# A change to a kernel

A Trainium2 kernel in Tile. Each change is traced through the code before it is run; then its result is given, and at the end why.

## The inputs

From the reference program:

~~~python
D_MODEL = 1024
BATCH = 1
SEQ = 1024
DEPTH = 1
N_MIXERS = 2
EPS = 1e-6
GDN_QK_HEADS = 8
GDN_V_HEADS = 16
GDN_HEAD_DIM = 128
GDN_CONV = 4
GDN_CHUNK = 64
GDN_QK_W = GDN_QK_HEADS * GDN_HEAD_DIM
GDN_V_W = GDN_V_HEADS * GDN_HEAD_DIM
GDN_CONV_W = 2 * GDN_QK_W + GDN_V_W
GDN_IN = GDN_CONV_W + GDN_V_W + 2 * GDN_V_HEADS
NSA_HEADS = 16
NSA_GROUPS = 4
NSA_HPG = NSA_HEADS // NSA_GROUPS
NSA_HEAD_DIM = 64
NSA_CMP_LEN = 32
NSA_CMP_STRIDE = 16
NSA_SLC_LEN = 64
NSA_TOP_K = 8
NSA_WINDOW = 512
NSA_QBLOCK = 128
NSA_Q_W = NSA_HEADS * NSA_HEAD_DIM
NSA_KV_W = NSA_GROUPS * NSA_HEAD_DIM
NSA_IN = 2 * NSA_Q_W + 6 * NSA_KV_W + 3 * NSA_HEADS
REL_BUCKETS = 32
REL_MAX_DIST = 128
NEG_INF = -1e30
N_HEADS_A = 4
HEAD_DIM_A = 64
W_A = N_HEADS_A * 2 * HEAD_DIM_A
N_HEADS_B = 4
HEAD_DIM_B = D_MODEL // 8
W_B = N_HEADS_B * HEAD_DIM_B
CONV_W = 4
Q_BLOCK = 128
MLSTM_CHUNK = 64
N_IN = 4 * W_A + 5 * W_B + 2 * N_HEADS_B + 2 * D_MODEL
_drawn_inputs = setup_inputs
def setup_inputs(seed=0):
    out = dict(first_inputs(seed))
    for name, value in second_inputs(seed + 1).items():
        if name != "x":
            out[name + "_2"] = value
    return out
def setup_inputs(seed=0):
    import zlib
    import numpy as np
    out = dict(_drawn_inputs(seed))
    spreads = {}
    factors = {'ada_b': 3.06}
    for name, (base, spread) in spreads.items():
        noise = np.random.default_rng([zlib.crc32(name.encode()), seed]).standard_normal(out[name].shape)
        drawn = base * np.exp(spread * noise) if base else spread * noise
        out[name] = jnp.asarray(drawn.astype(out[name].dtype))
    for name, factor in factors.items():
        out[name] = (out[name] * factor).astype(out[name].dtype)
    return out
~~~

## The kernel

This version passes the check below. Parts that the changes do not touch are left out, as marked.

~~~python
from collections import deque
from contextlib import ExitStack
import concourse.bass as bass
import concourse.tile as tile
from concourse import mybir
F32 = mybir.dt.float32
F32R = mybir.dt.float32r
AF = mybir.ActivationFunctionType
OP = mybir.AluOpType
PSUM = bass.MemoryType.PSUM
DRAM = bass.MemoryType.DRAM
T = 1024
D = 1024
# ... lines 14 to 16 left out
KD = D // 128
NCH = T // 128
def ap_of(a, offset, dims):
    return bass.AP(tensor=a.tensor, offset=a.offset + offset, ap=dims)
class Job:
    def __init__(self):
        self.done = self.ready = False
        self.out = None
class Pace:
# ... lines 26 to 29 left out
        self.slots, self.seen, self.count = {}, {}, {}
# ... lines 31 to 50 left out
    def ready(self, eng, boxes, write):
# ... lines 52 to 86 left out
    def cost(self, eng, op, outs, ins, args):
        n = 1
        for _, c in outs[0].ap[1:]:
# ... lines 90 to 106 left out
        if eng == "scalar":
            f = args.get("func", None)
# ... lines 109 to 117 left out
    def plan(self, eng, args, kw):
# ... lines 119 to 121 left out
        if kw.get("accum_out") is not None:
            outs.append(kw["accum_out"])
            ins = [a for a in ins if a is not outs[1]]
        box = lambda x: [b for b in map(self.box, x) if b]
        bo, bi = box(outs), box(ins)
        psum = box([a for a in ins if bass.MemoryType.PSUM in str(a.space)])
        return outs, ins, bo, bi, max(self.ready(eng, bo + psum, True), self.ready(eng, bi, False))
    def issue(self, eng, op, args, kw, plan):
        outs, ins, bo, bi, ready = plan
        start = max(self.t[eng], ready)
        if op == "dma_start":
            n = 4
            for _, c in outs[0].ap:
# ... lines 135 to 138 left out
        else:
# ... lines 140 to 144 left out
            if shared:
                self.port[eng].append((start, end))
        src = "dma" if op == "dma_start" else eng
        self.note(src, bo, end, True)
        self.note(src, bi, end, False)
        return start, end
class Engine:
    def __init__(self, net, name, eng):
        self.net, self.name, self.eng = net, name, eng
    def __getattr__(self, op):
        f = getattr(self.eng, op)
        def run(*args, **kw):
            net, pace = self.net, self.net.pace
            plan = pace.plan(None if self.name == "sync" else self.name, args, kw)
            if net.auto:
                start = max(plan[-1], pace.t[self.name]) if BUSY else plan[-1]
                slack = SLACK[self.name] + (net.es if self.name != "tensor" else 0)
                while start > pace.t["tensor"] + slack and net.fill():
# ... lines 163 to 187 left out
class Work:
    def __init__(self, net, slack):
        self.q, self.net, self.slack = deque(), net, slack
    def extend(self, items):
        for f, eng, *cond in items:
# ... lines 193 to 195 left out
            self.q.append((f, eng, *cond, *[None] * (2 - len(cond))))
    def due(self, force):
        f, eng, after, stage = self.q[0]
        if stage and stage not in self.net.past:
# ... lines 200 to 206 left out
        ap = after and after()
        return ap is None or pace.there(ap) <= (max(t, pace.t[eng]) if self is self.net.hot else t)
    def run(self, force=False):
        n = 0
        while self.q and self.due(force):
# ... lines 212 to 216 left out
    def flush(self):
        while self.q:
            self.q.popleft()[0]()
class Net:
    def __init__(self, ctx, tc, ins, out):
# ... lines 222 to 227 left out
        self.hp = pool(name="acts", bufs=16)
        self.wp = pool(name="weights", bufs=3)
        self.dp = pool(name="scratch", bufs=1, space=DRAM)
        self.pp = pool(name="pproj", bufs=2, space=PSUM)
        self.gp = pool(name="psmall", bufs=2, space=PSUM)
        self.gs = pool(name="pscan", bufs=2, space=PSUM)
        self.queue = deque()
        self.cur = self.parked = None
        self.hot, self.cold, self.side, self.lazy = (Work(self, x) for x in SLK)
# ... lines 237 to 242 stand in the diff
    def ps(self, name="g"):
        return self.gp.tile([128, 512], F32, name=name, tag="g")
    def pss(self, name):
        return self.gs.tile([128, 512], F32, name=name, tag="s")
    def act_slot(self, name):
        return self.hp.tile([128, 1024], F32R, name=name, tag="H")
    def big(self, tag):
        return self.sp.tile([128, 1024], F32, name=tag, tag=tag, bufs=2)
    def const(self, shape, name, dt=F32):
        return self.cp.tile(shape, dt, name=name)
    def split_lo(self, lo, full, hi, eng=None):
        if eng is None:
            t = self.pace.t
            eng = self.nc.gpsimd if t["gpsimd"] + self.pen < max(t["vector"], t["tensor"]) else self.nc.vector
        eng.tensor_tensor(lo, full, hi.bitcast(F32), OP.subtract)
    def step(self):
# ... lines 259 to 263 left out
        for job in (self.parked, self.cur):
            if job is None:
                continue
            try:
                if (next(job.gen) == "blocked" and job is self.cur and self.parked is None and self.queue
                        and ("scan", 0) not in self.past):
# ... lines 270 to 284 left out
    def defer(self):
        auto, self.auto = self.auto, False
        n = sum(w.run() for w in self.order)
# ... lines 288 to 295 left out
    def pump(self, main):
        for n in main:
            if not self.auto:
                for _ in range(n or 0):
                    self.step()
    def wait(self, job):
        n = self.n
        while not job.ready:
# ... lines 304 to 306 left out
    def drain(self, work):
        while work.q:
            self.step()
        return ()
    def need(self, job):
        while not job.done:
            self.step()
        if not job.ready:
            self.hot.flush()
    def wspec(self, w, row0, col0, m, n, stride):
        spec = dict(w=w, row0=row0, col0=col0, m=m, n=n, stride=stride, idx=len(self.wseq), ahead=2)
# ... lines 318 to 324 stand in the diff
            s["raw"] = raw[:, :n * m].rearrange("p (k c) -> p k c", c=m)
# ... lines 326 to 332 stand in the diff
            if s["m"] == 32:
                s["pair"] = t[:, :64 * s["n"]].rearrange("p (k x c) -> p k x c", x=2, c=32)
                self.nc.scalar.copy(s["pair"][:, :, 0], s["raw"])
                return
# ... lines 337 to 343 stand in the diff
                s["lo"] = s["pair"][:, :, 1]
                self.split_lo(s["lo"], s["raw"], s["pair"][:, :, 0])
                return
            s["lo"] = self.wp.tile([128, 512], F32R, name="wlo", tag="wlo")[:, :s["n"] * s["m"]]
            self.split_lo(s["lo"], s["raw"].rearrange("p k c -> p (k c)"), s["hi"])
    def wget(self, spec):
        i = spec["idx"]
        self.wlo(i)
        n = spec["ahead"]
        for d in range(n):
            self.whi(i + d + 1)
        for d in range(n, n + 2):
            self.wload(i + d + 1)
        if "pair" in spec:
            return [spec["pair"][:, k].rearrange("p x c -> p (x c)") for k in range(spec["n"])]
        v = [spec[x].rearrange("p (k c) -> p k c", c=spec["m"]) for x in ("hi", "lo")]
        return [(v[0][:, k], v[1][:, k]) for k in range(spec["n"])]
    def wnext(self, spec):
        for d in range(spec["ahead"]):
            self.wlo(spec["idx"] + d + 1)
    def mm3(self, out, wt, mv, start, stop):
        nc = self.nc
        nc.tensor.matmul(out, wt[0], mv[0], start=start, stop=False)
        nc.tensor.matmul(out, wt[0], mv[1], start=False, stop=False)
        nc.tensor.matmul(out, wt[1], mv[0], start=False, stop=stop)
    def product(self, w, col0, m, stride, acts, evac, halves=(0, 1), hook=None, after=None,
                pairs=None):
        job = Job()
        nk = w.shape[-2] // 128
        specs = [self.wspec(w, q * 128, col0, m, min(4, nk - q), stride) for q in range(0, nk, 4)]
        def gen():
            a = acts()
            yield from self.hold(job)
            ps = self.pp.tile([128, 1024], F32, name="proj", tag="pp")
            order = pairs or [(k, h) for k in range(nk) for h in halves]
            for n, (k, h) in enumerate(order):
                s = specs[k // 4]
                if "wt" not in s:
                    s["wt"] = self.wget(s)
                while len(a) <= k or a[k][h] is None or not self.there(a[k][h][1], False):
                    yield "later"
                self.mm3(ps[:m, h * 512:h * 512 + 512], s["wt"][k % 4], a[k][h], k == 0, k == nk - 1)
                if k % 4 == 0 and h == halves[-1]:
                    self.wnext(s)
                if n + 1 < len(order):
                    yield
                if hook and h == halves[-1]:
                    hook(k)
            while after and after not in self.past:
                yield "blocked"
            self.evacuate(evac(ps, job), ps, job)
        job.gen = gen()
        return job
    def hold(self, job):
        while len(self.held) > 1 and not self.held[0].ready:
            yield
        self.held = [*self.held[-1:], job]
    def narrow(self, w, col0, stride, acts, evac, pairs, psum=None, weights=None):
        job = Job()
        specs = [] if weights else [self.wspec(w, q * 128, col0, 32, 4, stride) for q in (0, 4)]
        def gen():
            a = acts()
            if psum:
                ps = psum()
            else:
                yield from self.hold(job)
                p = self.pp.tile([128, 1024], F32, name="proj", tag="pp")
                ps = [p[:, :512], p[:, 512:]]
            for k, h in pairs:
# ... lines 413 to 416 left out
                while len(a) <= k or a[k][h] is None or not self.there(a[k][h][1], False):
                    yield "later"
                for v in range(2):
                    self.nc.tensor.matmul(ps[h][:64], wt, a[k][h][v], start=k == 0 and v == 0, stop=k == KD - 1 and v == 1)
# ... lines 421 to 424 left out
            self.evacuate(evac(ps, job), ps[1], job)
        job.gen = gen()
        return job
    def evacuate(self, items, ps, job):
        self.hot.extend((*x, lambda: ps) for x in items)
        self.hot.extend([(lambda: setattr(job, "ready", True), 0)])
    def together(self, *jobs):
        todo = list(jobs)
        while todo:
            for j in tuple(todo):
                try:
                    r = next(j.gen)
# ... lines 437 to 444 left out
    def consts(self):
# ... lines 446 to 448 left out
        def rows(key, *parts):
            t = self.sp.tile([128, 128], F32, name=key, tag="softplus", bufs=3)
            n = 0
            for name, ap in parts:
                m = ap.shape[0]
                nc.sync.dma_start(t[n:n + m, :], ap)
                self.col[name] = (key, n, m)
                n += m
            self.rows[key] = t, n
        def late():
# ... lines 459 to 461 left out
            nc.sync.dma_start(self.prm[:, 0], ap_of(i["gdn_dt_bias"], 0, [[0, 128], [1, HV]]))
            nc.sync.dma_start(self.prm[:, 1], ap_of(i["gdn_a_log"], 0, [[0, 128], [1, HV]]))
# ... lines 464 to 481 left out
        self.cond = self.const([128, KD], "cond")
        nc.scalar.activation(self.cond, self.ones[:, :KD], AF.Silu)
# ... lines 484 to 496 left out
    def columns(self, *keys):
        for key in keys:
            src, m = self.rows[key]
# ... lines 500 to 502 left out
    def p(self, name, k=None):
        key, n, m = self.col[name]
# ... lines 505 to 512 left out
    def modulated(self):
        nc, i = self.nc, self.i
        tiles = {}
# ... lines 516 to 580 left out
        def hidden(k, half):
            if half == 0:
                self.hid_t[k] = self.act_slot("hid_hi"), self.act_slot("hid_lo")
            hi, lo = self.hid_t[k]
# ... lines 585 to 594 left out
        pair = self.sp.tile([128, KD, 2, 32], F32R, name="ba_w", tag="Vl", bufs=1)
# ... lines 596 to 615 left out
        w, sums = {}, {}
# ... lines 617 to 623 left out
        def product(ct, k0):
            if k0 == 0:
                sums[ct] = self.sp.tile([128, 128], F32, name="adga", tag="adgs", bufs=4)
            for k in range(4):
                c = cond[:, k0 + k:k0 + k + 1]
                if k0 + k:
                    nc.vector.scalar_tensor_tensor(sums[ct], w[0][:, k], c, sums[ct], op0=OP.mult, op1=OP.add)
                else:
                    nc.vector.tensor_scalar(sums[ct], w[0][:, k], c, None, op0=OP.mult)
            self.lent = False
        def add(c0):
            p = self.ps()
            for q in range(4):
                nc.tensor.matmul(p[:, q:q + 1], sums[c0 + q], self.ones[:, 0:1], start=True, stop=True)
            m = slice(16 + c0, 20 + c0)
            nc.vector.tensor_tensor(self.mod[:, m], p[:, :4], self.p("ada_b")[:, m], OP.add)
        def item(f, *a):
            return lambda: f(*a)
        for ct in range(KD):
# ... lines 643 to 744 left out
    def chan(self, col0, ct, alloc, after, pairs=None):
        def evac(ps, job):
            job.out = alloc()
            return self.conv_items(job.out, ps, lambda t: self.convw[:, t * 32 + ct:t * 32 + ct + 1])
        return self.product(self.i["gdn_w_in"], col0, 128, 6176, lambda: self.hid, evac,
                            after=after if after[1] >= 0 else None, pairs=pairs)
# ... lines 751 to 758 left out
    def job_z(self, h, pairs=None):
        j = h // 2
        def evac(ps, job):
            job.out = self.big("z") if j % 2 == 0 else self.sp.tile([128, 1024], F32, name="z", tag="v", bufs=4)
            return [(lambda: self.nc.scalar.activation(job.out, ps, AF.Silu), 0.6)]
        def hook(k):
# ... lines 765 to 767 left out
        return self.product(self.i["gdn_w_in"], 4096 + h * 128, 128, 6176, lambda: self.hid, evac, hook=hook,
                            after=(("v", j - 1) if j % 2 else ("finish", j - 2)) if j else None, pairs=pairs)
    def decay_rows(self, gt):
        nc = self.nc
        gdram = self.dp.tile([128, 128], F32, name="gdram")
        nc.sync.dma_start(gdram, gt)
        raw = self.sp.tile([128, 512], F32, name="graw", tag="ktok", bufs=2)
# ... lines 775 to 796 left out
            def f():
                p = self.ps("gb")
                nc.tensor.matmul(p, self.gsel[:, q, h:h + 1].to_broadcast([128, 128]), self.grow, start=True, stop=True)
                for n in range(4):
                    s = self.gc[:, 4 * q + n, h:h + 1]
                    nc.vector.scalar_tensor_tensor(e[:, 4 * q + n], p[:, n * 128:(n + 1) * 128], s, self.past0,
                                                   op0=OP.subtract, op1=OP.min)
# ... lines 804 to 809 left out
    def prep_k(self, j, job):
        nc, sp = self.nc, self.sp
# ... lines 812 to 822 left out
        def evac(q, p):
# ... lines 824 to 852 left out
    def prep_v(self, j, jobs):
        nc, sp, S = self.nc, self.sp, self.G[j]
        v = S["v"] = [sp.tile([128, 4, 256], F32, name="v", tag="v", bufs=4) for _ in range(2)]
        for a in range(2):
            yield from self.wait(jobs[a])
            def evac(q, p):
# ... lines 859 to 861 left out
    def prep_q(self, j, job):
        nc, sp, S = self.nc, self.sp, self.G[j]
# ... lines 864 to 867 left out
        def evac(q, p):
# ... lines 869 to 881 left out
    def blocks(self, j):
        nc, sp = self.nc, self.sp
# ... lines 884 to 888 left out
        half = slice(0, 64), slice(64, 128)
# ... lines 890 to 902 left out
            def f():
                nc.vector.tensor_tensor(t, Vl[:, 0:n, r:r + 1].to_broadcast([128, n, m]),
                                        Ul[:, r:r + 1, r + 1:].to_broadcast([128, n, m]), OP.mult)
                nc.vector.tensor_tensor(Vl[:, 0:n, r + 1:], Vl[:, 0:n, r + 1:], t, OP.subtract)
# ... lines 907 to 913 left out
        def get():
            for b, c0 in ((0, 0), (2, 0), (1, 32)):
                nc.sync.dma_start(self.VT[32 * b:32 * b + 32, :, c0:c0 + 32],
                                  vtd[16 * b:16 * b + 16].rearrange("u s c -> s u c"))
            for b in (1, 3, 0, 2):
                s = slice(32 * b, 32 * b + 32)
                nc.sync.dma_start(self.V[s, :, s], vd[16 * b:16 * b + 16].rearrange("u s c -> s u c"))
# ... lines 921 to 923 left out
    def levels(self, j):
        nc, sp, S = self.nc, self.sp, self.G[j]
# ... lines 926 to 930 left out
        half = [(slice(64 * q, 64 * q + 32), slice(64 * q + 32, 64 * q + 64)) for q in range(2)]
# ... lines 932 to 949 left out
        lo, hi = slice(0, 64), slice(64, 128)
# ... lines 951 to 970 left out
        nc, sp, S = self.nc, self.sp, self.G[j]
# ... lines 972 to 1033 left out
        nc, sp, S = self.nc, self.sp, self.G[j]
# ... lines 1035 to 1070 left out
    def work(self, name):
        return self.tc.tile_pool(name=name, bufs=2, reuse_waits="tile")
# ... lines 1073 to 1087 left out
        for n, ahead in enumerate(AH):
            self.wseq[n].update(idx=n, ahead=ahead)
        both = Job()
        both.gen = self.together(ba, K[0], Z[0][0])
# ... lines 1092 to 1123 left out
        self.order = [self.hot, self.cold, self.side, self.lazy]
# ... lines 1125 to 1154 left out
    def oload(self, r, h, bufs=5):
# ... lines 1156 to 1179 left out
    def out_jobs(self):
# ... lines 1181 to 1186 left out
        ps = {}
# ... lines 1188 to 1191 left out
        def evac(r, g, c):
            gate = self.gate[:, g * 512:(g + 1) * 512]
# ... lines 1194 to 1206 left out
        def product(r, g, h, cs, start, end, last=None):
            w = [spec[r, g, h][x] for x in ("hi", "lo")]
            while not self.osplit_there(r, h):
                yield "later"
            for c in cs:
                while start and not self.there(ps[r, g][c]):
                    yield "later"
                m = slice(c * 128, c * 128 + 128)
                self.mm3(ps[r, g][c], [o[:, m] for o in self.osp[r, h]], w, start, end is not None)
                if end and c % 2:
                    end(r, g, c)
                if last and c == cs[-1]:
                    last()
                yield
        def rounds(r, g, hs, ahead, start=True, end=evac):
            part = lambda h, cs, last=None: product(r, g, h, cs, start and h == hs[0], end if h == hs[-1] else None, last)
            for h in hs:
# ... lines 1224 to 1230 left out
                if h in (hs[0], hs[-2]):
                    t = spec[r, g, h + 1]
                    yield from part(h, (0, 1), lambda: self.wnext(s))
                    ahead(h)
                    self.wlo(t["idx"])
                    yield from part(h + 1, (0, 1))
                    ahead(h + 1)
# ... lines 1238 to 1241 left out
                else:
                    yield from part(h, (0, 1), lambda: self.wnext(s))
                    ahead(h)
# ... lines 1245 to 1259 left out
        def gen_a():
            while not all(j.ready for j in self.held):
# ... lines 1262 to 1267 left out
        def part_load(h):
            self.osplit(1, h - HV + 2)
            if len(self.part) < 2:
                t = self.sp.tile([128, 1024], F32, name="part", tag="h2", bufs=4)
                self.nc.sync.dma_start(t, self.pdram[len(self.part)])
                self.part.append(t)
# ... lines 1274 to 1279 left out
        def gen_c():
# ... lines 1281 to 1284 left out
            self.past.add("out")
            for k in self.unsplit_h():
                self.h2split(k)
        self.out_a, self.out_b, self.out_c = Job(), Job(), Job()
        self.out_a.gen, self.out_b.gen, self.out_c.gen = gen_a(), gen_b(), gen_c()
    def unsplit_h(self):
        return [k for k in self.hv if self.h2[k][0] is None]
    def h2split(self, k):
        v = self.hv[k]
        t = self.act_slot("h2hl")
        self.nc.scalar.copy(t[:, :512], v)
        self.split_lo(t[:, 512:], v, t[:, :512])
        self.h2[k][0] = t[:, :512], t[:, 512:]
    def out_phase(self):
        sp = self.sp
        self.hot.slack, self.es = OHS, OES
        self.pen = OPEN
        self.gate = self.bcast(self.gated, 1024, "gateb", sp, bufs=1)
        self.xdram = [self.dp.tile([128, 1024], F32, name=f"xdram{t}") for t in range(NCH)]
        self.h2 = [[None, None] for _ in range(KD)]
# ... lines 1305 to 1313 left out
    def norm_tokens(self, r):
        nc, sp = self.nc, self.sp
        x = []
        def load():
            if len(x) < 4:
                x.append(sp.tile([128, 1024], F32, name="x1", tag="x1", bufs=4))
# ... lines 1320 to 1322 left out
        for n, g in enumerate((0, 1) if r else (1, 0)):
            s = slice(g * 512, (g + 1) * 512)
            for q in range(4):
                while (r, g, q) not in self.yT:
# ... lines 1327 to 1347 left out
        for q in range(4):
            h.append(sp.tile([128, 1024], F32, name="h2", tag="h2", bufs=4))
# ... lines 1350 to 1354 left out
        for k in range(KD):
            p = self.pss("ht") if k % 2 else self.ps()
# ... lines 1357 to 1359 left out
            if r:
                t = self.act_slot("h2hl")
                nc.scalar.activation(t[:, :512], p, AF.Copy, scale=w)
                nc.vector.scalar_tensor_tensor(t[:, 512:], p, w, t[:, :512].bitcast(F32), op0=OP.mult, op1=OP.subtract)
                self.h2[k][1] = t[:, :512], t[:, 512:]
            else:
                self.hv[k] = sp.tile([128, 512], F32, name="hv", tag="hv", bufs=8)
                nc.vector.tensor_scalar(self.hv[k], p, w, None, op0=OP.mult)
                if "out" in self.past:
                    self.h2split(k)
            if k % 2:
                q = k // 2
# ... lines 1372 to 1379 stand in the diff
        for q in range(2):
            p = self.ps()
            for n in range(4):
                self.nc.tensor.transpose(p[:, n * 128:(n + 1) * 128],
                                         xT[:, (4 * q + n) * 128:(4 * q + n + 1) * 128], self.ident)
            evac(q, p)
            yield fill
    def qk_tiles(self, kind, h):
        def tile_(n):
# ... lines 1389 to 1392 left out
    def qk_items(self, kind, t, ps, s):
        nc = self.nc
        rows = slice(0, 64), slice(64, 128)
        def high(c, d):
            return lambda: nc.scalar.copy(t[c][d, s], ps[rows[c], s]), "scalar"
        def low(c, dst, d):
            return lambda: nc.vector.tensor_tensor(dst[d, s], ps[rows[c], s], t[c][rows[c], s].bitcast(F32),
                                                   OP.subtract), "vector"
# ... lines 1401 to 1404 left out
    def block2_jobs(self):
        nc, i = self.nc, self.i
        def plain(col0, tag, bufs, kind, m=128, after=None):
            def evac(ps, job):
                job.out = self.t4(tag, tag, bufs)
                dst, src = job.out[:m], ps[:m]
                if kind == "dve":
                    return [(lambda: nc.vector.tensor_copy(dst, src), 1.2)]
                return [(lambda: nc.scalar.activation(dst, src, kind), 0.5)]
            return self.pin(col0, evac, m, after=after)
        def first(col0, half, kind, store):
            def evac(ps, job):
                s = slice(512 * half, 512 * half + 512)
                if half == 0:
                    store[col0] = (self.qk_tiles(kind, 0) if kind in "qk" else
                                   self.mp.tile([128, 1024], F32, name="first", tag="M"))
                job.out = store[col0]
# ... lines 1422 to 1425 left out
            return self.pin(col0, evac, halves=(half,))
        def qk(col0, kind, h):
            def evac(ps, job):
                job.out = self.qk_tiles(kind, h)
                return self.qk_items(kind, job.out, ps, slice(0, 1024))
            return self.pin(col0, evac)
        def convd(col0, name, c, h):
            def evac(ps, job):
                job.out = self.t4(name, "qk", 6) if h else self.mp.tile([128, 1024], F32, name=name, tag="N", bufs=6)
                return self.conv_items(job.out, ps, lambda t: self.p("conv_qk", t * 8 + c))
            return self.pin(col0, evac)
# ... lines 1437 to 1439 left out
        def sums(ps, job):
            job.out = self.t4("prob", "prob", 4)[:8]
            def add(q, h):
                d, p = job.out[:, 512 * h:512 * h + 512], ps[h][32 * q:32 * q + 8]
                if q:
                    return lambda: nc.vector.tensor_tensor(d, p, d, OP.add), "vector"
                return lambda: nc.scalar.copy(d, p), "scalar"
            return [add(q, h) for q in range(2) for h in range(2)]
        self.igfg = self.narrow(i["w_in_2"], 4608, 6664, lambda: self.h2, sums, [(k, h) for k in range(KD) for h in range(2)])
        self.pre.append([first(c, 1, k, store) for c, k in kinds])
        self.ajobs = [self.pre[1]]
        for h in range(1, 4):
            o = h * 128
            self.ajobs.append([qk(o, "q", h), qk(512 + o, "k", h),
                               plain(1024 + o, "xT", 2, AF.Copy), plain(1536 + o, "zT", 2, AF.Silu)])
        self.mjobs = []
        for h in range(4):
            o = h * 128
            self.mjobs.append([convd(2560 + o, "kT", 4 + h, h), plain(3072 + o, "xT", 2, AF.Copy, after=("mv", h - 1) if h else None),
                               convd(2048 + o, "qT", h, h), plain(3584 + o, "xT", 2, AF.Sigmoid, after=("mo", h - 1)),
# ... lines 1460 to 1494 stand in the diff
        nc = self.nc
        def hi():
            self.macts[k] = (self.act_slot("mhi"), self.act_slot("mlo"))
            nc.scalar.copy(self.macts[k][0], self.merged[k])
        def lo():
            h, l = self.macts[k]
            for c, eng in ((0, nc.vector), (1, nc.gpsimd)):
                s = slice(512 * c, 512 * c + 512)
                self.split_lo(l[:, s], self.merged[k][:, s], h[:, s], eng)
        return [(hi, 0.5), (lo, 0.7)]
    def att_consts(self):
# ... lines 1506 to 1514 left out
        nc.sync.dma_start(lq.rearrange("p a d -> p (a d)"), ap_of(i["lambda_qk_2"], 0, [[0, 128], [1, 256]]))
# ... lines 1516 to 1522 left out
        nc.vector.tensor_scalar(self.nlam, e[:, 1:2], lam_init, None, op0=OP.subtract)
        nc.vector.tensor_tensor(self.nlam, self.nlam, e[:, 0:1], OP.subtract)
        self.na = self.sp.tile([128, 4], F32, name="na", bufs=1)
        nc.vector.tensor_scalar(self.na, self.p("norm_a"), 1.0 - lam_init, None, op0=OP.mult)
    def attention(self, h):
        nc, sp = self.nc, self.sp
# ... lines 1529 to 1535 left out
        yield from self.token_major(vT, lambda q, p: nc.scalar.copy(
            v[:, 4 * q:4 * q + 4].rearrange("p n d -> p (n d)"), p), 1)
        if h == 3:
            self.past.add(("mo", -1))
        y = sp.tile([128, 8, 128], F32, name="y", tag="y", bufs=1)
        ssy = sp.tile([128, 8], F32, name="ssy", tag="ssy")
        sums = sp.tile([128, 2, 8], F32, name="sums", tag="sums")
        junk = sp.tile([128, 128], F32, name="junk", tag="junk", bufs=1)
        prob, pTs = {}, {}
        def scores(i, c):
            S = 128 * (i + 1)
            q = qs[c][:, i * 128:(i + 1) * 128]
            t = prob[i, c] = self.t4("prob", "prob", 4)[:, :S]
            mx = sp.tile([128, 2], F32, name="mx", tag="mx", bufs=4)
            for n, a in enumerate(range(0, S, 512)):
                b = min(S, a + 512)
                sc = self.pss("sc")
# ... lines 1553 to 1560 left out
            nc.scalar.activation(t, t, AF.Exp, bias=mx[:, n:n + 1], scale=0.125, accum_out=sums[:, c, i:i + 1])
        def combine(i):
            rt = sp.tile([128, 1], F32, name="rt", tag="rt")
            nc.vector.reciprocal(rt, sums[:, 1, i:i + 1])
            nc.vector.scalar_tensor_tensor(rt, rt, self.nlam, sums[:, 0, i:i + 1], op0=OP.mult, op1=OP.mult)
            nc.vector.scalar_tensor_tensor(prob[i, 0], prob[i, 1], rt, prob[i, 0], op0=OP.mult, op1=OP.add)
        def transposes(i):
            pT = pTs[i] = sp.tile([128, 8, 128], F32, name="pT", tag="pT", bufs=1)
            for q in range(0, i + 1, 4):
# ... lines 1570 to 1575 left out
                nc.scalar.copy(dst, p[:, :m * 128])
# ... lines 1577 to 1605 left out
        nc.vector.scalar_tensor_tensor(ro, sums[:, 0], EPS, sums[:, 0], op0=OP.mult, op1=OP.mult)
# ... lines 1607 to 1611 left out
        yield from self.head_out(self.ya, y, ro, self.na[:, h:h + 1], jobs[3].out)
    def head_out(self, store, y, ro, w, zT):
        nc = self.nc
        for q, eng in ((0, nc.vector), (1, nc.gpsimd)):
            s = slice(4 * q, 4 * q + 4)
            eng.tensor_tensor(y[:, s], y[:, s], ro[:, s, None].to_broadcast([128, 4, 128]), OP.mult)
        out = (self.mp.tile([128, 1024], F32, name="yh", tag="M") if store is self.ya else
               self.mp.tile([128, 1024], F32, name="yh", tag="N", bufs=6))
        yield 3
        def evac(q, p):
            s = slice(512 * q, 512 * q + 512)
            nc.vector.scalar_tensor_tensor(out[:, s], p, w, zT[:, s], op0=OP.mult, op1=OP.mult)
        yield from self.token_major(y.rearrange("p n d -> p (n d)"), evac, 1)
        store.append(out)
    def mlstm_gates(self):
        nc, sp, i = self.nc, self.sp, self.i
# ... lines 1628 to 1631 left out
        nc.sync.dma_start(bi, ap_of(i["b_if_2"], 0, [[1, 4], [1, 1]]))
        bf = tl([128, 4], "b_f")
        nc.sync.dma_start(bf, ap_of(i["b_if_2"], 4, [[0, 128], [1, 4]]))
# ... lines 1635 to 1666 left out
        nc.vector.tensor_tensor(r1, b, m, OP.subtract)
        rd = self.dp.tile([4, 1024], F32, name="rdram")
        nc.sync.dma_start(rd, r1)
        self.rdram = rd
        nc.vector.tensor_tensor(pack[0:4], ic, b, OP.subtract)
# ... lines 1672 to 1674 left out
        nc.vector.tensor_tensor(dc[:, :, None], bL, mL, OP.subtract)
        nc.vector.tensor_tensor(c3(pack[96:100]), c3(pack[0:4]), dc[:, :, None].to_broadcast([4, 8, 128]), OP.add)
        nc.vector.tensor_tensor(dc, dc, mp, OP.add)
        dd = self.dp.tile([4, 8], F32, name="ddram")
        nc.sync.dma_start(dd, dc)
        self.decay = tl([128, 4, 8], "decay")
        nc.sync.dma_start(self.decay.rearrange("p h n -> p (h n)"), ap_of(dd, 0, [[0, 128], [1, 32]]))
# ... lines 1682 to 1685 left out
        for q in range(2):
# ... lines 1687 to 1691 left out
            s = slice(4 * q, 4 * q + 4)
# ... lines 1693 to 1697 left out
    def mlstm(self, h):
        nc, sp = self.nc, self.sp
        jobs = self.mjobs[h]
        Dm = sp.tile([128, 8, 128], F32, name="Dm", tag="prob", bufs=4)
        nc.sync.dma_start(Dm, ap_of(self.rdram, h * 1024, [[0, 128], [128, 8], [1, 128]]))
# ... lines 1703 to 1714 left out
        yield from self.token_major(jobs[1].out, lambda q, p: nc.scalar.copy(
            v1[:, 4 * q:4 * q + 4, :128], p.rearrange("p (n d) -> p n d", d=128)), 1)
        self.past.add(("mv", h))
# ... lines 1718 to 1720 left out
        yield from self.token_major(jobs[3].out, lambda q, p: nc.scalar.copy(flat(ot, q), p), 1)
        self.past.add(("mo", h))
# ... lines 1723 to 1726 left out
        def ahead(n):
            ch = slice(n * 128, (n + 1) * 128)
            p = self.pss("kq")
            nc.tensor.matmul(p[:, :128], kT[:, ch], qT[:, ch], start=True, stop=True)
            P[n] = sp.tile([128, 128], F32, name="P", tag="P")
            nc.vector.scalar_tensor_tensor(P[n], p[:, :128], 128 ** -0.5, Dm[:, n], op0=OP.mult, op1=OP.mult)
            if n + 1 < NCH:
                vw = sp.tile([128, 129], F32, name="vw", tag="vw")
                nc.gpsimd.tensor_scalar(vw, v1[:, n], self.wk[:, n, h:h + 1], None, op0=OP.mult)
                pS = self.pss("kv")
                nc.tensor.matmul(pS[:, :129], kt[:, n], vw, start=True, stop=True)
                st[n + 1] = sp.tile([128, 129], F32, name="st", tag="st", bufs=3)
                if n:
                    nc.vector.scalar_tensor_tensor(st[n + 1], st[n], self.decay[:, h, n:n + 1], pS[:, :129],
                                                   op0=OP.mult, op1=OP.add)
                else:
                    nc.vector.tensor_copy(st[n + 1], pS[:, :129])
        def out(n):
            ch = slice(n * 128, (n + 1) * 128)
# ... lines 1746 to 1761 left out
        ahead(0)
        yield 1
        for n in range(NCH):
            if n + 1 < NCH:
                ahead(n + 1)
# ... lines 1767 to 1772 left out
        yield from self.head_out(self.yb, y, ro, self.p("norm_b", h), jobs[4].out)
    def heads(self):
        self.ya, self.yb = [], []
# ... lines 1776 to 1780 left out
        yield from self.mlstm_gates()
        for h in range(4):
            if h:
                self.queue.extend(self.ajobs[h + 1] if h < 3 else self.mjobs[0])
            yield from self.attention(h)
        for h in range(4):
            if h < 3:
                self.queue.extend(self.mjobs[h + 1])
# ... lines 1789 to 1806 stand in the diff
        nc, i, sp = self.nc, self.i, self.sp
        wo, X = {}, {}
        def split(k):
            for c in range(2):
                spec = self.wo[k][c]
                for d in range(4):
                    self.wload(spec["idx"] + d)
                if k == 0:
                    self.wlo(spec["idx"])
                    wo[k, c] = (spec["hi"], spec["lo"])
                    continue
                hi, lo = (sp.tile([128, 512], F32R, name=x_, tag="wo", bufs=28) for x_ in ("wohi", "wolo"))
                raw = spec["raw"][:, 0]
                nc.scalar.copy(hi, raw)
                self.split_lo(lo, raw, hi, nc.vector if c else nc.gpsimd)
                wo[k, c] = (hi, lo)
# ... lines 1823 to 1825 left out
        def step(t, k, c, p):
            s = slice(t * 128, (t + 1) * 128)
            self.mm3(p, (self.macts[k][0][:, s], self.macts[k][1][:, s]), wo[k, c], k == 0, k == KD - 1)
# ... lines 1829 to 1832 left out
        def post(t, ss, pn):
            nc.vector.tensor_tensor(ss[:, 0:1], ss[:, 0:1], ss[:, 1:2], OP.add)
            ro = self.rsqrt_mean(ss[:, 0:1], D, "rfin")
            for c in range(2):
                s = slice(c * 512, c * 512 + 512)
                nc.vector.scalar_tensor_tensor(pn[:, s], pn[:, s], ro, X[t][:, s], op0=OP.mult, op1=OP.add)
                nc.sync.dma_start(self.out[0, t * 128:(t + 1) * 128, s], pn[:, s])
        def new():
            return sp.tile([128, 2], F32, name="ss", tag="ss"), self.mp.tile([128, 1024], F32, name="o", tag="N", bufs=6)
        def wide():
            p = self.pp.tile([128, 1024], F32, name="po", tag="pp")
            return [p[:, :512], p[:, 512:]]
        split(0)
        P = [wide(), wide(), [self.ps(), self.ps()], [self.pss("po"), self.pss("po")]]
        for k in range(KD):
            if k + 1 < KD:
# ... lines 1849 to 1855 stand in the diff
            if k == 0:
                for ts in ((2, 3), (0, 1)):
                    for c in range(2):
                        for t in ts:
                            step(t, k, c, P[t][c])
                continue
            for t in range(4):
                for c in range(2):
                    step(t, k, c, P[t][c])
                if k == KD - 1:
# ... lines 1866 to 1869 left out
        for t in range(4, NCH):
            load(t)
            st = new()
            p = wide() if t < 6 else [self.ps(), self.ps()] if t < 7 else [self.pss("po"), self.pss("po")]
            for c in range(2):
                for k in range(KD):
# ... lines 1876 to 1879 left out
    def run(self):
        with self.tc.manual_schedule():
# ... lines 1882 to 1886 left out
            self.gp0 = self.ctx.enter_context(self.tc.tile_pool(name="gate0", bufs=1, reuse_waits="tile"))
# ... lines 1888 to 1893 left out
_INS = ["x", "c", "ada_w", "ada_b", "norm_g", "gdn_w_in", "gdn_conv_w", "gdn_a_log", "gdn_dt_bias", "gdn_norm_w",
        "gdn_w_out", "final_g", "norm_pre_2", "norm_post_2", "w_in_2", "b_if_2", "conv_qk_2", "lambda_qk_2",
        "norm_a_2", "norm_b_2", "w_a_2", "w_b_2", "w_out_2"]
# ... lines 1897 to 1899 left out
def kernel(**inputs):
# ... lines 1901 to 1905 left out
    for name in _INS:
        a = np.ascontiguousarray(inputs[name])
        arrays[f"in_{name}"] = a
        ins[name] = nc.dram_tensor(f"in_{name}", a.shape, mybir.dt.from_np(a.dtype), kind="ExternalInput").ap()
    out = nc.dram_tensor("out_0", (1, T, D), F32, kind="ExternalOutput").ap()
# ... lines 1911 to 1914 left out
~~~

## The check

Each version is built for the chip and then run in the instruction-level simulator with its race detector on. The run must end, and the outputs must be finite and agree with the reference within bounds. A version can fail by a data race, a semaphore race, a deadlock, NaN or inf, wrong values, a read of memory that it has not written, or a refusal by the build. The simulator fills memory that was never written with NaN and refuses most reads of bytes that still belong to an earlier tile. Tile gives a tile its slot at its first write; tiles of one tag take their slots in the order in which the code first writes them, while other ready work may be reordered; a deadlock over slots is found when the kernel is built.

## Change 1, to the kernel above

~~~diff
--- before.py
+++ after.py
@@ -237,6 +237,7 @@
         self.order = [self.cold, self.hot, self.side, self.lazy]
         self.n, self.past, self.held = 0, set(), []
         self.wseq, self.wn = [], 0
+        self.wlimit = None
         self.es = 0.0
         self.osp, self.oraw, self.lent = {}, {}, False
         self.pen = 0.6
@@ -318,7 +319,7 @@
         self.wseq.append(spec)
         return spec
     def wload(self, i):
-        if i < len(self.wseq) and "raw" not in self.wseq[i]:
+        if i < (self.wlimit or len(self.wseq)) and "raw" not in self.wseq[i]:
             s = self.wseq[i]
             n, m, st = s["n"], s["m"], s["stride"]
             raw = self.wp.tile([128, 512], F32, name="wraw", tag="wraw")
@@ -326,7 +327,7 @@
             self.nc.sync.dma_start(s["raw"], ap_of(s["w"], s["row0"] * st + s["col0"],
                                                    [[st, 128], [128 * st, n], [1, m]]))
     def whi(self, i):
-        if i < len(self.wseq) and not {"hi", "pair"} & self.wseq[i].keys():
+        if i < (self.wlimit or len(self.wseq)) and not {"hi", "pair"} & self.wseq[i].keys():
             self.wload(i)
             s = self.wseq[i]
             t = self.wp.tile([128, 512], F32R, name="whi", tag="whi")
@@ -337,7 +338,7 @@
             s["hi"] = t[:, :s["n"] * s["m"]]
             self.nc.scalar.copy(s["hi"], s["raw"].rearrange("p k c -> p (k c)"))
     def wlo(self, i):
-        if i < len(self.wseq) and "lo" not in self.wseq[i]:
+        if i < (self.wlimit or len(self.wseq)) and "lo" not in self.wseq[i]:
             self.whi(i)
             s = self.wseq[i]
             if s["m"] == 32:
@@ -1372,8 +1373,8 @@
                 nc.gpsimd.tensor_scalar(x[q], x[q], r1[:, q:q + 1], None, op0=OP.mult)
                 nc.sync.dma_start(self.xdram[4 * r + q], x[q])
             yield 1
-    def pin(self, col0, evac, m=128, halves=(0, 1), after=None):
-        return self.product(self.i["w_in_2"], col0, m, 6664, lambda: self.h2, evac, halves, after=after)
+    def pin(self, col0, evac, m=128, halves=(0, 1), after=None, hook=None):
+        return self.product(self.i["w_in_2"], col0, m, 6664, lambda: self.h2, evac, halves, after=after, hook=hook)
     def t4(self, name, tag, bufs=2):
         return self.sp.tile([128, 1024], F32, name=name, tag=tag, bufs=bufs)
     def token_major(self, xT, evac, fill):
@@ -1460,35 +1461,46 @@
                                plain(4096 + o, "zT", 2, AF.Silu)])
         self.merged, self.gates2 = {}, {}
         self.cjobs = []
-        def gate(ct, br):
+        def gate(ct, br, hook=None):
             def evac(ps, job):
-                g = (self.gp0.tile([128, 1024], F32, name="gate0", tag="gate0") if (ct, br) in ((0, 0), (7, 1)) else
-                     self.t4("gate", "gate", 3))
-                self.gates2[ct, br] = g
-                r = [(lambda: nc.scalar.activation(g, ps, AF.Sigmoid), 0.6)]
-                if (ct, br) == (7, 1):
-                    for k in range(3):
-                        r += self.merge_split(k)
-                return r
-            return self.pin(4616 + 1024 * br + ct * 128, evac)
-        def branch(ct, br):
+                g = (self.gp0.tile([128, 1024], F32, name="gate0", tag="gate0") if (ct, br) == (0, 0) else
+                     self.t4("gate", "gate", 4))
+                (self.gates2 if (ct, br) == (0, 0) else self.gpend)[ct, br] = g
+                return [(lambda: nc.scalar.activation(g, ps, AF.Sigmoid), 0.6)]
+            return self.pin(4616 + 1024 * br + ct * 128, evac, hook=hook)
+        def branch(n):
+            ct, br = order[n]
+            def acts():
+                for key in order[n:n + 2]:
+                    self.gate_load(*key)
+                return self.yacts[4 * br:4 * br + 4]
             def evac(ps, job):
                 g = self.gates2.pop((ct, br))
                 if br == 0:
                     m = self.merged[ct] = (self.mp.tile([128, 1024], F32, name="merged", tag="M") if ct < 4 else
                                            self.mp.tile([128, 1024], F32, name="merged", tag="N", bufs=6))
-                    return [(lambda: nc.vector.tensor_tensor(m, ps, g, OP.mult), 1.2),
-                            *(x for k in ((3, 4) if ct == 6 else ()) for x in self.merge_split(k))]
+                    return [(lambda: nc.vector.tensor_tensor(m, ps, g, OP.mult), 1.2)]
                 m = self.merged[ct]
                 eng = nc.vector if ct >= 6 else nc.gpsimd
                 return [(lambda: nc.vector.tensor_tensor(g, ps, g, OP.mult), 1.2),
                         (lambda: eng.tensor_tensor(m, m, g, OP.add), 0.3),
-                        *(x for k in ((6, 5) if ct == 6 else ()) for x in self.merge_split(k))]
-            return self.product(i["w_b_2" if br else "w_a_2"], ct * 128, 128, 1024,
-                                lambda: self.yacts[4 * br:4 * br + 4], evac)
-        for ct in range(6):
-            self.cjobs += [gate(ct, 0), gate(ct, 1), branch(ct, 0), branch(ct, 1)]
-        self.cjobs += [f(ct, br) for f in (gate, branch) for ct in (6, 7) for br in (0, 1)]
+                        *(self.merge_split(ct) if ct < 6 else ())]
+            return self.product(i["w_b_2" if br else "w_a_2"], ct * 128, 128, 1024, acts, evac)
+        def ahead(k):
+            if k == 1:
+                self.quad_load(0, 0)
+                self.quad_load(0, 1)
+            elif k in (3, 5):
+                self.quad_prep(k // 2 - 1)
+        self.gpend, self.gdram = {}, {}
+        self.yacts = [None] * 8
+        self.T, self.t3, self.qraw, self.qw = {}, [], [{} for _ in self.QUADS], {}
+        order = [(ct, br) for c in range(0, KD, 2) for br in range(2) for ct in (c, c + 1)]
+        self.cjobs = [gate(0, 0), gate(0, 1), gate(1, 0), gate(1, 1, ahead)]
+        self.first_branch = self.wlimit = len(self.wseq)
+        quads = Job()
+        quads.gen = self.quads()
+        self.cjobs += [quads, *map(branch, range(len(order)))]
         self.macts = {}
         self.wo = [[self.wspec(i["w_out_2"], k * 128, c * 512, 512, 1, 1024) for c in range(2)] for k in range(KD)]
     def merge_split(self, k):
@@ -1789,18 +1801,147 @@
             else:
                 self.queue.append(self.cjobs[0])
             yield from self.mlstm(h)
+    QUADS = range(2, KD)
+    def gate_store(self):
+        for key in list(self.gpend):
+            self.gdram[key] = self.dp.tile([128, 1024], F32, name=f"gdram{key[0]}{key[1]}")
+            self.nc.sync.dma_start(self.gdram[key], self.gpend.pop(key))
+    def gate_load(self, ct, br):
+        if (ct, br) not in self.gates2:
+            self.gates2[ct, br] = self.t4("gate", "gate", 4)
+            self.nc.sync.dma_start(self.gates2[ct, br], self.gdram[ct, br])
+    def quad_load(self, q, half):
+        if q >= len(self.QUADS):
+            return
+        ct, R = self.QUADS[q], self.qraw[q]
+        for c, k in (((0, 1),) if half else ((0, 0), (1, 0), (1, 1))):
+            if c:
+                t = self.sp.tile([128, 512], F32, name="qraw", tag=("F", "F3")[q % 2], bufs=3 + q % 2)
+            else:
+                t = self.wp.tile([128, 512], F32, name="wraw", tag="wraw")
+            R[c, k] = t
+            self.nc.sync.dma_start(t.rearrange("p (k c) -> p k c", c=128),
+                                   ap_of(self.i["w_in_2"], 512 * k * 6664 + 4616 + 1024 * c + ct * 128,
+                                         [[6664, 128], [128 * 6664, 4], [1, 128]]))
+    def quad_prep(self, n):
+        nc = self.nc
+        q, p = divmod(n, 7)
+        if q >= len(self.QUADS):
+            return
+        R = self.qraw[q]
+        sub = lambda d, a, b: nc.vector.tensor_tensor(d, a, b, OP.subtract)
+        if p == 1:
+            R["s1"] = self.sp.tile([128, 512], F32, name="s1", tag=("F", "F3")[q % 2], bufs=3 + q % 2)
+            nc.vector.tensor_tensor(R["s1"], R[1, 0], R[1, 1], OP.add)
+            sub(R[1, 0], R[0, 0], R[1, 0])
+            sub(R[0, 0], R["s1"], R[0, 0])
+        if p == 5:
+            sub(R[0, 1], R[0, 1], R[0, 0])
+        src = R[((0, 0), (0, 0), (0, 1), "s1", (1, 0), (0, 1), (1, 1))[p]]
+        hi = self.wp.tile([128, 512], F32R, name="whi", tag="whi")
+        lo = self.wp.tile([128, 512], F32R, name="wlo", tag="wlo")
+        nc.scalar.copy(hi, src)
+        self.split_lo(lo, src, hi)
+        self.qw[n] = [x.rearrange("p (k c) -> p k c", c=128) for x in (hi, lo)]
+    def third(self, k):
+        hi, lo = self.h2[k][1]
+        self.nc.scalar.copy(hi, self.t3[k])
+        self.split_lo(lo, self.t3[k], hi)
+    def quads(self):
+        nc = self.nc
+        while "sums" not in self.past:
+            yield "later"
+        last = len(self.QUADS) - 1
+        for q, ct in enumerate(self.QUADS):
+            job = Job()
+            yield from self.hold(job)
+            ps = self.pp.tile([128, 1024], F32, name="proj", tag="pp")
+            a, b, c = ps[:, :512], ps[:, 512:], self.ps()
+            ga, gb = self.t4("gate", "gate", 4), self.t4("gate", "gate", 4)
+            g = {(x, y): t[:, 512 * y:512 * y + 512] for x, t in enumerate((ga, gb)) for y in range(2)}
+            add = lambda d, p, e: nc.vector.tensor_tensor(d, p, e, OP.add)
+            sig = lambda d, s: nc.scalar.activation(d, s, AF.Sigmoid)
+            for p in range(7):
+                n = 7 * q + p
+                self.quad_prep(n + 2)
+                if p == 0:
+                    self.quad_load(q + 1, 0)
+                if p == 4:
+                    self.quad_load(q + 1, 1)
+                if q == last and p >= 5:
+                    self.wlimit = None
+                    self.wlo(self.first_branch + p - 5)
+                bank = (a, b, a, b, c, b, c)[p]
+                w = self.qw.pop(n)
+                for j in range(4):
+                    mv = (self.h2[j][0], self.T.get((2, j)), self.h2[4 + j][0], self.T.get((1, j)), self.h2[j][1],
+                          self.h2[4 + j][1], self.T.get((4, j)))[p]
+                    self.mm3(bank, (w[0][:, j], w[1][:, j]), mv, j == 0 and p in (0, 1, 4), j == 3)
+                    yield
+                if p == 0:
+                    nc.scalar.copy(g[0, 1], a)
+                elif p == 1:
+                    add(g[1, 0], b, g[0, 1])
+                elif p == 2:
+                    sig(g[0, 0], a)
+                elif p == 3:
+                    add(g[1, 1], b, g[0, 1])
+                else:
+                    x = ((1, 1), (0, 1), (1, 0))[p - 4]
+                    add(g[x], bank, g[x])
+                    sig(g[x], g[x])
+                if q == 0 and p < 2:
+                    self.third(2 * p)
+                    self.third(2 * p + 1)
+                if p == 2:
+                    self.gate_store()
+                if q == last:
+                    for y in ((), (), (0,), (1,), (2, 6), (3, 7), (4, 5))[p]:
+                        self.y_split(y)
+            self.gpend[ct, 0], self.gpend[ct, 1] = ga, gb
+            job.ready = True
+        for key in ((0, 0), (1, 0)):
+            if key not in self.gpend:
+                self.gate_load(*key)
+        self.gate_store()
+    def y_split(self, n):
+        nc = self.nc
+        y = (self.ya + self.yb)[n]
+        hi, lo = ((self.act_slot(x) if n >= 6 else
+                   self.sp.tile([128, 1024], F32R, name=x, tag="T", bufs=12)) for x in ("yhi", "ylo"))
+        nc.scalar.copy(hi, y)
+        for c, eng in ((0, nc.vector), (1, nc.gpsimd)):
+            s = slice(512 * c, 512 * c + 512)
+            self.split_lo(lo[:, s], y[:, s], hi[:, s], eng)
+        self.yacts[n] = [(hi[:, :512], lo[:, :512]), (hi[:, 512:], lo[:, 512:])]
     def merge(self):
         nc, sp = self.nc, self.sp
-        self.yacts = []
         self.queue.extend(self.cjobs[1:])
-        for y in self.ya + self.yb:
-            hi, lo = (sp.tile([128, 1024], F32R, name=x, tag="ysp", bufs=16) for x in ("yhi", "ylo"))
-            nc.scalar.copy(hi, y)
-            for c, eng in ((0, nc.vector), (1, nc.gpsimd)):
-                s = slice(512 * c, 512 * c + 512)
-                self.split_lo(lo[:, s], y[:, s], hi[:, s], eng)
-            self.yacts.append([(hi[:, :512], lo[:, :512]), (hi[:, 512:], lo[:, 512:])])
-            yield 3
+        tt = {(x, k): sp.tile([128, 1024], F32R, name="tsum", tag="T", bufs=12) for x in (2, 1, 4) for k in range(4)}
+        sub = lambda d, a, b: nc.vector.tensor_tensor(d, a, b, OP.subtract)
+        def whole(k, r, tag, bufs, eng=nc.vector):
+            t = sp.tile([128, 512], F32, name="whole", tag=tag, bufs=bufs)
+            hi, lo = (x.bitcast(F32) for x in self.h2[k][r])
+            eng.tensor_tensor(t, hi, lo, OP.add)
+            return t
+        def split(x, k, src):
+            t = tt[x, k]
+            nc.scalar.copy(t[:, :512], src)
+            self.split_lo(t[:, 512:], src, t[:, :512])
+            self.T[x, k] = t[:, :512], t[:, 512:]
+        for k in range(4):
+            b11, b12, b22 = whole(k, 0, "F", 3), whole(k, 1, "F3", 4), whole(k + 4, 1, "F", 3)
+            sub(b11, b12, b11)
+            split(1, k, b11)
+            sub(b12, b22, b12)
+            self.t3.append(b12)
+            sub(b22, b22, b11)
+            split(2, k, b22)
+            b21 = whole(k + 4, 0, "F", 3, nc.gpsimd)
+            sub(b21, b21, b22)
+            split(4, k, b21)
+            yield 0
+        self.past.add("sums")
         self.need(self.cjobs[-1])
         self.auto = False
     def final(self):
@@ -1849,7 +1990,7 @@
                 split(k + 1)
             if k == 0:
                 self.npost = self.bcast(i["norm_post_2"], 1024, "npost", sp, bufs=1)
-                for f, _ in self.merge_split(7):
+                for f, _ in self.merge_split(6) + self.merge_split(7):
                     f()
             if k >= 4:
                 load(k - 4)
~~~

### Trace

1. Hunks in order.
 - `wlimit` added; it caps `wload`, `whi`, `wlo`.
 - `pin` passes a `hook`.
 - Gates: tag "gate" goes from 3 to 4 bufs. Only (0,0) uses `gate0`; the others go to `gpend`.
 - `branch(n)` follows `order`; `acts` loads gates back from DRAM.
 - `ahead`, and a `quads` job for ct 2..7.
 - New `gate_store`, `gate_load`, `quad_load`, `quad_prep`, `third`, `quads`, `y_split`: tags wraw/whi/wlo (3), "F" (3), "F3" (4), "T" (12), H (16), PSUM pp and g.
 - `merge` builds the sums; `final` splits merged 6 and 7.

2. Is the seven-product scheme right? Take A as weights: `R[0,0]`=A11, `R[0,1]`=A12, `R[1,0]`=A21, `R[1,1]`=A22. Prep p=1 gives s1=A21+A22, then `R[1,0]`=A11-A21=S3, then `R[0,0]`=s1-A11=S2. Prep p=5 gives A12-S2=S4. In `merge`, b11 becomes T1=B12-B11, b12 becomes T3=B22-B12, b22 becomes T2=B22-T1, and b21 becomes B21-T2. The products are A11·B11, S2·T2, A12·B21, S1·T1, S3·T3, S4·B22, A22·(B21-T2).

3. Outputs, with P1..P7 as those products in issue order.
 - `g[0,1]`=P1. `g[1,0]`=P1+P2.
 - `sig(g[0,0], a)` sees bank a=P1+P3=C11.
 - `g[1,1]`=P2+P4+P1, then +P5 gives C22.
 - `g[0,1]` += b=P2+P4+P6 gives C12.
 - `g[1,0]` += c=P5+P7 gives C21, the sign of T4 being absorbed.
 All four match Winograd's form.

4. PSUM flags: start is `j == 0 and p in (0, 1, 4)`, the first write to banks a, b and c for each quad. Later passes continue with start False after a read. The Trainium skill's PSUM page allows a synchronised read mid-group and says the last-matmul flag changes nothing. The three banks are separate, so no start clears another group's bits.

5. Does `third` spoil h2 for other readers? It overwrites `h2[k][1]`, k=0..3, at q=0, p=0 and 1. The last readers of the original half 1 are gates (0,0)..(1,1), queued before quads, and `whole(k, 1)`, finished before "sums". Tile orders the overwrite after the reads traced earlier. Pass 4 reads `h2[j][1]` as T3; pass 5 reads `h2[4+j][1]`, untouched. The branches read only `yacts`.

6. Weight slots. At gate(1,1) its two specs are the last below `wlimit`, so no preload runs on. At k=1 the two wraw tiles fit; at k=3 `quad_prep(0)` takes the third whi, and at k=5 `quad_prep(1)` takes the first spec's, whose matmuls ended at k=3. In quads, prep n+2 reuses pass n-1's slot. Raw: A=R00, B=R01, C=next R00 at p=0, A again at p=4; R00 was last read in prep 5, issued at p=3. At the last quad, n+2=42 gives q=6, which returns, and `wlo(first_branch)` and +1 take the free slots at p=5 and 6.

7. F3: the four t3 tiles fill all four slots when `quad_load(1, 0)` asks for two at q=0, p=0. Cycle? The sync queue waits for `third(0)` and `third(1)` at the end of p=0. Those need scalar, vector or gpsimd and earlier PE reads, nothing later on sync. The loads then proceed. "F" holds exactly R10, R11 and s1 for an even quad; by the next even load at q+1, p=0, prep 6 has finished.

8. Gate slots: (0,1), (1,0), (1,1), then ga0 fill four. gb0 is first written by `add(g[1, 0], b, g[0, 1])` at p=1 and needs the release of (0,1), whose store is issued at p=2. Does the store depend on that add? Its sync predecessors are the F3 loads, which need only third(0) and third(1), ahead of the add on their engines. Its data need an earlier sigmoid. PE p=2 writes bank a, free after the p=0 copy. No cycle; the add just waits. From q=1 on, two slots are free each time.

9. Is gate(1,1)'s sigmoid issued before its store? `gpend` is filled in `evac`, while the activation waits in `hot`. By the end of p=2 some 36 further matmuls have been traced, and `due` compares against that PE time; the pacing bodies are partly left out. The item is an ordinary one whose only condition is the PSUM tile. An unwritten read is unlikely but not closed by a printed line.

10. Slots for y: "T" has 12. y0 and y1 come after p=2 and p=3 of the last quad, when the T2 four are free after p=1; y2 and y3 use the T1 four, free after p=3; y4 and y5 the T4 four after p=6. y6 and y7 use H slots: 12 of 16 h2 tiles have had their last read by the end of p=4. The 12 `merge_split` tiles for ct<6 take the other H slots; ct 6 and 7 are split in `final`, after the last branch has read y6 and y7. The counts fit exactly.

11. Gate read-back: branch n loads order[n] and order[n+1]. (0,0) is already in `gates2`; (1,0) is loaded at the end of quads, where it is in `gdram`, and (7,*) is stored by the final `gate_store`. A pop occurs at branch n's own evac, after which that key is never requested. Each DRAM tile is written before its load in trace order, and its dependency is tracked.

12. Could the hook take "F" too early? `ahead(1)` holds two of three F slots until `quad_prep` runs. Were it to fire before `merge`'s last `whole`, vector would wait on prep ops behind it. The hook comes over two gates into the queue (about 48 matmuls each), and `fill` only lets PE catch up to vector time less slack; the sums take roughly seven vector ops of 512 per k, four times. The two lengths are comparable, and the deciding lines of `fill` are left out, so this stays the main risk.

13. Space: "ysp" 65536 bytes gives way to T 49152 + F 6144 + F3 8192, plus one gate 4096: net +2048 if nothing else shares these tags. The total cannot be formed here.

14. Weighed: algebra, flags, slot rotation and read-back all close. The riskiest accesses are gb0's first write, closed by the independent `gate_store`, and the early F load, which rests on pacing. The forecast is a pass, with a slot deadlock the leading alternative.

Verdict before the run: it passes the check (chance of passing: 74 in 100).

### Result

The version deadlocked.

~~~text
DeadlockException: Deadlock detected!
Tile qraw_16040 (needed by I-16041, InstDMACopy from kernel.py::169) is waiting for a slot of tag 'F3' of pool 'merge' (bufs=4); all of that tag's slots are held by whole_15766, whole_15834, whole_15911, whole_15983.
Tile whole_15988 (needed by I-15992, InstTensorTensor from kernel.py::169) is waiting for a slot of tag 'F' of pool 'merge' (bufs=3); all of that tag's slots are held by qraw_15953, qraw_15955, whole_15971.
If the tiles on a line above must be live at the same time, raise bufs= for their tag or give some of them another tag.
  line 2052, in kernel: with tile.TileContext(nc) as tc:
~~~

## Trying a fix

Step 12 found this. `whole_15988`, the last `b22`, wants "F" while `qraw_15953` and `qraw_15955` from `ahead(1)` and `b11` `whole_15971` hold all three; `qraw_16040` waits behind it for `third`. The repair must hold gate (1,1), hence its hook, until "sums"; this keeps the prefetch.

~~~diff
--- before.py
+++ after.py
@@ -1497,5 +1497,7 @@
         self.T, self.t3, self.qraw, self.qw = {}, [], [{} for _ in self.QUADS], {}
         order = [(ct, br) for c in range(0, KD, 2) for br in range(2) for ct in (c, c + 1)]
-        self.cjobs = [gate(0, 0), gate(0, 1), gate(1, 0), gate(1, 1, ahead)]
+        summed = Job()
+        summed.gen = self.summed()
+        self.cjobs = [gate(0, 0), gate(0, 1), gate(1, 0), summed, gate(1, 1, ahead)]
         self.first_branch = self.wlimit = len(self.wseq)
         quads = Job()
@@ -1848,4 +1850,7 @@
         self.nc.scalar.copy(hi, self.t3[k])
         self.split_lo(lo, self.t3[k], hi)
+    def summed(self):
+        while "sums" not in self.past:
+            yield "later"
     def quads(self):
         nc = self.nc
~~~

Every `whole` now precedes `ahead(1)` in the code, so the two early loads wait only for vector work already issued. `third(0)` and `third(1)` then free two F3 slots for the next loads. No buffer is added. The remaining risks are the left-out lines of `step`, which must accept a second waiting job, the pacing of the sigmoid of gate (1,1) before its store, and a fault in the later phases that the deadlock hid. A pass is likely. Chance of passing: 77 in 100.

The patched version stopped with an error in the simulator.

~~~text
RuntimeError: I-16086: start=False matmul into proj_16029 outside an open accumulation group in that PSUM bank (none started, already stopped, or the data belongs to another group): missing start=True?
~~~

### A second try, on top of the first

The first deadlock is gone: the build ended and the simulator ran, where a second fault shows. I-16086 is a `start=False` matmul into `proj_16029`, most likely the quads' PSUM tile. `mm3` there gets stop as `j == 3` on every pass, but start only for `p in (0, 1, 4)`. Pass 0 therefore closes bank `a`, and pass 2 continues it without a start. The same slip is at passes 3 and 5 on `b` and pass 6 on `c`. Step 4 argued from the chip's flags and missed the closed group. A repair must make each pass a whole group and carry the sums in SBUF. Moving the stop later would instead make the evacuations at passes 0, 1, 3 and 4 read open groups, which the check might refuse.

~~~diff
--- before.py
+++ after.py
@@ -1882,5 +1882,5 @@
                     mv = (self.h2[j][0], self.T.get((2, j)), self.h2[4 + j][0], self.T.get((1, j)), self.h2[j][1],
                           self.h2[4 + j][1], self.T.get((4, j)))[p]
-                    self.mm3(bank, (w[0][:, j], w[1][:, j]), mv, j == 0 and p in (0, 1, 4), j == 3)
+                    self.mm3(bank, (w[0][:, j], w[1][:, j]), mv, j == 0, j == 3)
                     yield
                 if p == 0:
@@ -1889,11 +1889,15 @@
                     add(g[1, 0], b, g[0, 1])
                 elif p == 2:
-                    sig(g[0, 0], a)
+                    add(g[0, 0], a, g[0, 1])
+                    sig(g[0, 0], g[0, 0])
                 elif p == 3:
-                    add(g[1, 1], b, g[0, 1])
+                    add(g[1, 1], b, g[1, 0])
+                    add(g[0, 1], b, g[1, 0])
                 else:
                     x = ((1, 1), (0, 1), (1, 0))[p - 4]
                     add(g[x], bank, g[x])
                     sig(g[x], g[x])
+                    if p == 4:
+                        add(g[1, 0], c, g[1, 0])
                 if q == 0 and p < 2:
                     self.third(2 * p)
~~~

Every pass now opens and closes its own group. The sums stay the same: g[0,0]=P1+P3, g[1,1]=P1+P2+P4+P5, g[0,1]=P1+P2+P4+P6, g[1,0]=P1+P2+P5+P7. No tile or slot is added, and each add has one PSUM input. Three vector adds per quad are new and shift the pacing a little. What remains is a fault after this point, such as a wrong value or a race in the y slots or the DRAM gates; a pass is likely. Chance of passing: 82 in 100.

The patched version passed the check.

The last run confirms that both faults are gone for the check; the patched version was not run on a chip. The patch cures the deadlock with more order than needed, since the job `summed` holds all of gate (1,1) and gives up overlapping its matmuls with the sums; calling the loads and preps of `ahead` at the start of `quads`, after its wait, should be enough, so "must hold gate (1,1)" says too much. It also gives up adding in PSUM, and "A repair must make each pass a whole group" was not shown, since the later stop was not tried. That the sigmoid of gate (1,1) comes before its store still rests on pacing, with lines of `due` left out. "wait only for vector work" is false: `b21` is written on gpsimd and `split` copies on scalar.

## Why change 1 failed

The rule that decides the deadlock comes from the check's description: tiles of one tag are first written in code order, and the message shows tiles written early holding their slots while reads of them are still to come, however late in the code those reads stand. Before the change nothing printed in `merge` shared a tag with a queued job's weights; the y splits had 16 slots of "ysp" for 16 tiles.

The second rule comes from the simulator's message: a matmul with `start=False`, issued as `mm3` issues them here, needs a group that is open, and a stop so issued closes it. The old gates ran one group from `k == 0` to `k == nk - 1` and were read after it. The Trainium skill's PSUM page gives the last-matmul flag no effect, so to this second fault only the checker objects: the first patched version did build, and on a chip its later passes would have added to the bank. The second patch meets the check and mends nothing that a chip would have got wrong.

On a chip. The build stops while the instructions are being ordered, so no program exists and nothing reaches a chip.

The trace in hindsight. Step 12 asked the right question and then let it go: "The two lengths are comparable", with a pass forecast on unseen pacing. Nothing printed orders the hook after the sums. `self.queue.extend(self.cjobs[1:])` precedes the k loop, engine calls may run `net.fill()`, and `quads` itself opens with `while "sums" not in self.past`, so the matmul stream was expected to get ahead. With only pacing behind it, the case of the hook firing before the last `whole` needed a count of the slots, and that count ends in a deadlock.

Step 12 did not say which call ends the hold that it puts at "until `quad_prep` runs"; `R[1, 0]` and `R[1, 1]` wait for preps 4 and 6, inside `quads`, and prep 4 takes the weight slot of pass 1, which reads the sum made from that same `b22`. It did not note that b11 and b22 must be live together, which makes two borrowed slots of three fatal.

Step 7 counted F as "exactly R10, R11 and s1", leaving out `merge`'s wholes. Its finding of no F3 cycle assumed that vector could reach `third`.

Step 4 read the stop flag by what the chip does with it. The check keeps account of open groups as well, so the stop at `j == 3` needed to be matched with a start in every pass, as the patched version does. Step 14 then wrote that "algebra, flags, slot rotation and read-back all close"; under the check the flags did not, nor did the slots of F.

To carry over. When a hook in a queued job takes slots of a tag that another, interleaved routine is still using, look for a printed condition that orders the two. If only pacing does, count the slots for the hook firing in the middle of that routine, and find where each borrowed tile has its last read. For a PSUM bank under this check, the next matmul issued as `mm3` issues them here, on the same partitions after a stop, must carry a start, which overwrites the sum at its output, so a sum that goes on can take an add outside the bank, or a later stop where nothing reads the sum before it.
